# A change to a kernel

A Trainium2 kernel in raw Bass. Each change is traced through the code before it is run; then its result is given, and at the end why.

## The inputs

From the reference program:

~~~python
D_MODEL = 2048
BATCH = 1
SEQ = 256
DEPTH = 1
D_RNN = 2048
N_RNN_BLOCKS = 8
RNN_BLOCK = D_RNN // N_RNN_BLOCKS
CONV_WIDTH = 4
LRU_C = 8.0
N_Q_HEADS = 32
N_KV_HEADS = 4
HEAD_DIM = 64
Q_GROUP = N_Q_HEADS // N_KV_HEADS
WINDOW = 128
ATTN_BLOCK = 128
ROPE_THETA = 10000.0
D_FF = 4 * D_MODEL
RMS_EPS = 1e-6
NEG_INF = -1e30
IN_SPLITS = (D_RNN, D_RNN, N_Q_HEADS * HEAD_DIM, N_KV_HEADS * HEAD_DIM, N_KV_HEADS * HEAD_DIM, D_MODEL, D_MODEL)
IN_OFFSETS = tuple(int(o) for o in np.cumsum(IN_SPLITS)[:-1])
D_IN = int(sum(IN_SPLITS))
Q_CHUNK = 128
A_CONFIGS = ((128, 1), (512, 4), (2048, 16))
N_A_GROUPS = len(A_CONFIGS)
A_HEADS_PER_GROUP = 4
A_HEADS = N_A_GROUPS * A_HEADS_PER_GROUP
A_BLOCK = 128
B_HEADS = 8
MOBA_BLOCK = 256
MOBA_TOPK = 3
C_KV_HEADS = 3
C_GROUP = 4
C_HEADS = C_KV_HEADS * C_GROUP
CMP_STRIDE = 16
CMP_LEN = 2 * CMP_STRIDE
CMP_HIDDEN = 128
SLC_BLOCK = 64
SLC_TOPN = 16
WIN = 512
FORCE_SCORE = 1e9
N_HEADS = A_HEADS + B_HEADS + C_HEADS
def setup_inputs(seed=0):
    out = dict(first_inputs(seed))
    for name, value in second_inputs(seed + 1).items():
        if name != "x":
            out[name + "_2"] = value
    return out
def setup_inputs(seed=0):
    import zlib
    import numpy as np
    out = dict(_drawn_inputs(seed))
    spreads = {}
    factors = {'b_rg_a': 8.0,
     'b_rg_x': 8.0,
     'attn_sinks': 3.353,
     'norm_attn_2': 4.933,
     'conv_b_2': 6.184,
     'norm_mlp_2': 5.65}
    for name, (base, spread) in spreads.items():
        noise = np.random.default_rng([zlib.crc32(name.encode()), seed]).standard_normal(out[name].shape)
        drawn = base * np.exp(spread * noise) if base else spread * noise
        out[name] = __import__('jax').numpy.asarray(drawn.astype(out[name].dtype))
    for name, factor in factors.items():
        out[name] = (out[name] * factor).astype(out[name].dtype)
    return out
~~~

## The kernel

This version passes the check below. Parts that the changes do not touch are left out, as marked.

~~~python
from contextlib import ExitStack
import concourse.bass as bass
import numpy as np
from concourse import mybir
F32 = mybir.dt.float32
F32R = mybir.dt.float32r
I32 = mybir.dt.int32
ALU = mybir.AluOpType
ACT = mybir.ActivationFunctionType
AX = mybir.AxisListType
P = 128
S = 256
D = 2048
NC_D = D // P
EPS = 1e-6
HD = 64
# ... lines 17 to 19 left out
HALF = SUB // 2
# ... lines 21 to 40 left out
for _name, _n, _ in STREAM:
# ... lines 42 to 45 left out
N_PARAM = 0
# ... lines 47 to 57 left out
        self.eng, self.sem, self.base, self.i, self.per, self.k = eng, sem, 0, 0, 0, 0
# ... lines 59 to 85 left out
def program(nc, dram):
    with ExitStack() as ctx:
# ... lines 88 to 100 left out
        w_raw = place("w_raw", [P, 2, SUB * P])
# ... lines 102 to 104 left out
        h2 = place("h2", [P, NC_D, 2, S], F32R)
        h_hi, h_lo = h2[:, :, 0, :], h2[:, :, 1, :]
# ... lines 107 to 170 left out
        par = place("par", [P, N_PARAM])
        const = place("const", [P, N_CONST])
        ones = place("ones", [P, P])
# ... lines 174 to 197 left out
        bias_line = nc.dram_tensor("bias_line", (32, 512), F32, kind="Internal").ap()
        PS = ctx.enter_context(nc.psum_tensor("PS", [P, 8, 512], F32))
        def sem(name):
            return ctx.enter_context(nc.semaphore(name))
# ... lines 202 to 207 stand in the diff
        w_landed = [sem(f"w_landed{s}") for s in range(2)]
        hi_ready = sem("hi_ready")
        lo_ready = sem("lo_ready")
        half_done = sem("half_done")
# ... lines 212 to 222 left out
        raw_hi = sem("raw_hi")
        raw_lo = sem("raw_lo")
# ... lines 225 to 316 left out
        def units_done(u):
            return 4 + 2 * u + 2
        block = ctx.enter_context(nc.Block())
        @block.sync
# ... lines 321 to 328 stand in the diff
            def load(name, lo, hi, subs):
                with sp.Fori(lo, hi) as i:
                    for s in range(2):
                        load_unit(name, i, s, subs)
            def load_bias(buf, e, slot, head):
                base = bias_rows[head]
                for blk, (c0, n) in enumerate([(0, P), (P, S)]):
                    src = bass.AP(base.tensor, base.offset + (S - 1 - P * blk), [[511, P], [1, n]])
                    sp.dma_start(buf[:, slot, c0:c0 + n], src).then_inc(bias_landed[e], 16)
            bias_buf = [bias_a, bias_b]
            def load_biases(job0, head0, slots, t, e):
                sp.wait_ge(s2_read, job0 + 2 * t + e + 1)
                for g in range(slots):
# ... lines 342 to 351 stand in the diff
                if name == "MA":
                    sp.wait_ge(o1_free, 1 + NC_D)
                    sp.dma_start(table[:], dram["table"]).then_inc(late_landed, 16)
                if name == "A2":
                    sp.wait_ge(bias_stored, 512)
                    sp.wait_ge(std_ready, 5)
                    with sp.Fori(0, n // 2) as i:
# ... lines 359 to 377 left out
                elif name == "OA":
                    load_unit(name, 0, 0, subs)
                    with sp.Fori(0, 3) as t:
# ... lines 381 to 386 left out
            for g in range(4):
                own = slice(4 * g, 4 * g + 4)
                sp.wait_ge(x_new, 32 + 4 * g + 4)
                sp.dma_start(dram["out"][:, own, :], qy[:, own, :]).then_inc(out_stored, 16)
            sp.wait_ge(out_stored, 64)
        @block.gpsimd
        def _(pool):
            pool.sem_inc(ss_step, 2)
            pool.wait_ge(x_landed[3], 16)
            pool.dma_start(const[:], dram["const"]).then_inc(small_landed, 16)
            pool.dma_start(pos_i[:], dram["pos"].partition_broadcast(P)).then_inc(small_landed, 16)
            pool.dma_start(sinks[:], dram["sinks"].partition_broadcast(P)).then_inc(small_landed, 16)
# ... lines 399 to 417 left out
            pool.dma_start(mask1[:], dram["mask1"]).then_inc(mask1_landed, 16)
# ... lines 419 to 438 left out
            for norm in range(1, 4):
                if norm % 2:
                    add_squares(norm)
                elif norm == 2:
                    pool.wait_ge(line_stored, 64)
                    for hd in range(32):
                        pool.wait_ge(half_done, units_done(U0["DN0"] + 2 * hd))
# ... lines 446 to 450 left out
            pool.dma_start(cw1[:], dram["cw1"]).then_inc(consts2_landed, 16)
            pool.wait_ge(half_done, units_done(U0["C2"]))
            pool.dma_start(cw2[:], dram["cw2"]).then_inc(consts2_landed, 16)
            pool.dma_start(cpe[:], dram["cpe"]).then_inc(consts2_landed, 16)
            pool.wait_ge(bias_stored, 512)
            pool.dma_start(cmask[:], dram["cmask"]).then_inc(consts2_landed, 16)
# ... lines 457 to 467 left out
            for kv in range(KV_C):
                for uu in range(2):
# ... lines 470 to 475 left out
                    for half in range(2):
                        own, other = slice(HD * half, HD * half + HD), slice(HD - HD * half, P - HD * half)
                        pool.tensor_copy(q2s[own, 1, :], qk2[other, 20 + 2 * kv + uu, :]).then_inc(q2_swapped, 1)
# ... lines 479 to 520 left out
        def _(pe):
            pe.sem_inc(half_done, 4)
# ... lines 523 to 527 left out
            def half_unit(u, s, hf, n, bank, rhs, k0, start, stop, ready=None, wide=True, slot=None, order=None):
                if wide:
                    w0, w1 = ((slot if slot is not None else w2[:, 2 * s + hf])[:, part, :] for part in range(2))
                    pe.wait_ge(hi_ready, 2 * u + hf + 1)
                    for k in range(n):
                        if ready:
                            pe.wait_ge(ready[0], ready[1] + k0 + k + 1)
                        pe.matmul(PS[:, bank, :], w0[:, k * P:(k + 1) * P],
                                  rhs[:, k0 + k].rearrange("p a b -> p (a b)"), start=start and k == 0, stop=False)
                    pe.wait_ge(lo_ready, 4 + 2 * u + hf + 1)
                    for k in range(n):
                        mm = pe.matmul(PS[:, bank, S:2 * S], w1[:, k * P:(k + 1) * P],
                                       rhs[:, k0 + k, 0, :], start=False, stop=stop and k == n - 1)
                    mm.then_inc(half_done, 1)
                else:
                    pe.wait_ge(lo_ready, 4 + 2 * u + hf + 1)
                    order = list(order or range(n))
                    for k in order:
                        if ready:
                            pe.wait_ge(ready[0], ready[1] + k0 + k + 1)
                        w0, w1 = (w[:, 2 * s + hf, k * P:(k + 1) * P] for w in (w_hi, w_lo))
                        r = rhs[:, k0 + k]
                        last = stop and k == order[-1]
                        acc = PS[:, bank, 0:S]
                        pe.matmul(acc, w0, r[:, 0, :], start=start and k == order[0], stop=False)
                        pe.matmul(acc, w0, r[:, 1, :], start=False, stop=False)
# ... lines 554 to 566 stand in the diff
                        mm = pe.matmul(PS[:, bank, S:2 * S], w_lo[:, 2 * s + hf, k * P:(k + 1) * P],
                                       rhs[:, k0 + offs[hf] + k, 0, :], start=False, stop=stop and hf == 1 and k == n1 - 1)
                    mm.then_inc(half_done, 1)
            def first_pair(name, rhs, ready, norm, n_hi, bank):
                u, pair = U0[name], [(0, 0), (1, 1)]
                pe.wait_ge(acc_free, T0[name] + 2)
                def follow(k):
                    if norm is not None:
                        add_square(norm, k)
                    pe.wait_ge(ready[0], ready[1] + k + 1)
                def high(s, hf, k):
                    c = HALF * hf + k
                    pe.matmul(PS[:, bank + s, :], w_hi[:, 2 * s + hf, k * P:(k + 1) * P], rhs[:, c].rearrange("p a b -> p (a b)"),
                              start=c == 0, stop=False)
                def low_part(s, hf, k):
# ... lines 582 to 597 stand in the diff
                    follow(HALF + k)
                    for s in range(2):
                        high(s, 1, k)
                        mm = low_part(s, 1, k)
                mm.then_inc(half_done, 3)
            def first_three(name, rhs, ready, extra, banks):
                u = U0[name]
                pe.wait_ge(acc_free, T0[name] + 2)
                pe.wait_ge(hi_ready, 2 * u + 5)
                pe.wait_ge(lo_ready, 4 + 2 * u + 5)
                for hf in range(2):
                    if hf:
                        pe.wait_ge(hi_ready, 2 * u + 6)
                        pe.wait_ge(lo_ready, 4 + 2 * u + 6)
                    slots = [joint_place(extra, n, hf) for n in range(3)]
                    for k in range(HALF):
                        c = HALF * hf + k
                        pe.wait_ge(ready[0], ready[1] + c + 1)
# ... lines 616 to 620 left out
                    mm.then_inc(half_done, 5 if hf else 1)
            def product_three(name, n, rhs, ready, extra, banks, behind):
                u = U0[name]
                def unit(c, bank, evicted):
                    pe.wait_ge(acc_free, 2 + T0[name] + evicted)
                    half_unit(u + c, c % 2, 0, HALF, bank, rhs, 0, True, False)
                    half_unit(u + c, c % 2, 1, HALF, bank, rhs, HALF, False, True)
                first_three(name, rhs, ready, extra, banks)
# ... lines 629 to 632 left out
                for upto, then in behind:
# ... lines 634 to 638 left out
                    return
                with pe.Fori(done // 2, n // 2) as i:
                    for s in range(2):
                        pe.wait_ge(acc_free, T0[name] + 2 * i + s + 1)
# ... lines 643 to 655 stand in the diff
                            mid(i, s)
                        half_unit(u, s, 1, n1, s, rhs, n0, False, True, follow, wide)
                        if norm == 5 and follow:
# ... lines 659 to 668 stand in the diff
                    pair(i)
            def product2(name, n, rhs, ready, subs=SUB):
                n0, n1 = split_sizes(subs)
                def pair(i):
                    for s in range(2):
                        pe.wait_ge(acc_free, T0[name] + 2 * i + s + 1)
                        for part in range(2):
                            u = U0[name] + 4 * i + 2 * s + part
                            follow = ready if isinstance(i, int) and s == 0 else None
                            if follow:
                                half_unit(u, part, 0, n0, s, rhs, part * subs, part == 0, False, follow)
                                half_unit(u, part, 1, n1, s, rhs, part * subs + n0, False, part == 1, follow)
                            else:
                                whole_unit(u, part, n0, n1, s, rhs, part * subs, part == 0, part == 1)
# ... lines 683 to 685 left out
                if name == "DN1":
                    for k in range(2 * n - 8, 2 * n):
                        s, part = k // 2 % 2, k % 2
                        pe.wait_ge(acc_free, T0[name] + k // 2 + 1)
                        for hf in range(2):
                            half_unit(U0[name] + k, part, hf, HALF, s, rhs, HALF * (2 * part + hf), part + hf == 0, part + hf == 2,
                                      slot=turned(w3c, (k - 26) % 3, hf) if k > 24 else None)
            def pair_v(name, i, first, odd, mid=None):
# ... lines 694 to 699 left out
                for s in range(2):
                    if s and mid:
                        mid()
                    for hf in range(2):
                        pe.wait_ge(lo_ready, 4 + 2 * (U0[name] + 2 * i + s) + hf + 1)
                        for k in range(HALF // 2):
                            w0, w1 = (w[:, 2 * s + hf, k * S:(k + 1) * S] for w in (w_hi, w_lo))
                            c = HALF * s + HALF // 2 * hf + k
                            for th in range(2):
                                acc = PS[:, 5 * odd + th, 0:S]
                                a0, a1 = (a[:, c, th * P:(th + 1) * P] for a in (h_hi, h_lo))
# ... lines 711 to 713 left out
                        mm.then_inc(half_done, 1)
            def sum_features(norm):
                if norm in (0, 2, 4, 5):
# ... lines 717 to 719 left out
                    pe.matmul(PS[:, 7, 0:S], ones[:], sq_sum[:], start=True, stop=True).then_inc(sums_ready, 1)
                    if norm in (2, 5):
                        return
                    for th in range(2):
                        mm = pe.matmul(PS[:, 6, th:th + 1], sq_sum[:, th * P:(th + 1) * P], ones[:, 0:1], start=True, stop=True)
# ... lines 725 to 728 left out
                pe.matmul(PS[:, 7, 0:S], ones[:], sq_sum[:], start=True, stop=False)
                if norm == 1:
                    keep_busy(4, d_hi[:, 0, 0:P], d2[:, 0].rearrange("p a b -> p (a b)"))
                elif norm == 3:
                    keep_busy(4, u_hi[:, 0, 0:P], u2[:, 0].rearrange("p a b -> p (a b)"))
                pe.wait_ge(sq_ready, NC_D * (norm + 1))
                pe.matmul(PS[:, 7, 0:S], ones[:], tmp[1][:, 0:S], start=False, stop=True).then_inc(sums_ready, 1)
            def add_square(norm, c):
                if c == 0:
                    pe.wait_ge(std_ready, norm)
                    pe.wait_ge(ss_step, 2 + NC_D * norm)
                pe.wait_ge(sq_ready, NC_D * norm + c + 1)
                mm = pe.matmul(PS[:, 7, 0:S], ones[:], tmp[c % 2][:, 0:S], start=c == 0, stop=c == NC_D - 1)
                mm.then_inc(ss_step if c < NC_D - 1 else sums_ready, 1)
# ... lines 743 to 750 stand in the diff
                for hx in range(4):
                    s, hf = hx // 2, hx % 2
                    u = U0["RG"] + 2 * bh + s
                    pe.wait_ge(lo_ready, 4 + 2 * u + hf + 1)
# ... lines 755 to 765 left out
                    mm.then_inc(half_done, 1)
# ... lines 767 to 771 left out
            def rotate_mid(i, s):
                if not (isinstance(i, int) and s == 0):
                    rotate(2 * i + s - 1, 1 - s)
            product("Q", 18, h2, mid=rotate_mid, peel=True)
            rotate(17, 1)
            product("Y", 16, h2)
# ... lines 778 to 907 left out
            def scores_c(e):
                own, other = slice(HD * e, HD * e + HD), slice(HD - HD * e, P - HD * e)
# ... lines 910 to 1045 left out
            for h in range(NC_D // 2):
                pe.wait_ge(acc_free, T0["OB"] + max(1, 2 * h))
                pe.wait_ge(lo_ready, 4 + 2 * U0["OB"] + h + 1)
# ... lines 1049 to 1051 left out
                for n, (j, k) in enumerate(steps):
# ... lines 1053 to 1059 left out
                    mm = pe.matmul(acc, w1, h_hi[:, 6 + k, :], start=False, stop=k == SUB_B - 1)
                mm.then_inc(half_done, 1)
            for hx in range(2):
                product(f"FU{hx}", 44, f2, ready=None if hx else (h_ready, 4 + 2 * NC_D),
# ... lines 1064 to 1066 left out
        names = [n for n, _, _ in STREAM]
        subs_of = {n: k for n, _, k in STREAM}
        pairs_of = {n: k // 2 for n, k, _ in STREAM}
# ... lines 1070 to 1087 left out
                link.end(trips)
        @block.scalar
        def _(act):
            link = Link(act, act_link)
# ... lines 1092 to 1098 stand in the diff
                n, off = (n0, 0) if hf == 0 else (n1, n0)
                if hf == 0:
                    act.wait_ge(w_landed[s], 16 * pair + 16)
                act.wait_ge(half_done, 4 * pair + 2 * s + hf + 1)
                act.activation(w_hi[:, 2 * s + hf, 0:n * P], w_raw[:, s, off * P:(off + n) * P], ACT.Copy)\
                    .then_inc(hi_ready, 1)
# ... lines 1105 to 1113 left out
            def unit_part_hi(pair, s, hf, dst, done):
                act.wait_ge(w_landed[s], 16 * pair + 16)
                act.wait_ge(half_done, done)
                act.activation(dst, w_raw[:, s, hf * HALF * P:(hf + 1) * HALF * P], ACT.Copy).then_inc(hi_ready, 1)
# ... lines 1118 to 1132 left out
            def gain_hi(gain, behind):
                for i in range(NC_D // 2):
                    for c in (2 * i, 2 * i + 1):
                        act.wait_ge(x_new, n_x[0] + (2 * i + 2 if i else c + 1))
                        act.activation(h_hi[:, c, :], x[:, c, :], ACT.Identity, scale=pcol(gain, c)).then_inc(h_hi_ready, 1)
                    behind(i)
                n_x[0] += NC_D
            def wide_square(out, k):
                own = slice(4 * k, 4 * k + 4)
                act.activation(out[:, own, :], x[:, own, :], ACT.Square).then_inc(sq_ready, 4)
# ... lines 1143 to 1145 left out
            def branch_gain(gain, c):
                act.activation(qy[:, c, :], qy[:, c, :], ACT.Identity, scale=pcol(gain, c)).then_inc(gain_scaled, 1)
# ... lines 1148 to 1152 left out
            def round_h(gain):
                with act.Fori(0, NC_D // 4) as i:
                    for s in range(4):
                        c = 4 * i + s
                        act.wait_ge(hv_ready, n_hv[0] + c + 1)
                        act.activation(h_hi[:, c, :], tmp[(4, 5, 0, 1)[s]][:, 0:S], ACT.Identity, scale=pcol(gain, c))\
                            .then_inc(h_hi_ready, 1)
                n_hv[0] += NC_D
            def raw_high(k):
                act.wait_ge(x_landed[k], 16)
# ... lines 1163 to 1185 stand in the diff
                act.wait_ge(xr_ready, 2 + c + 1)
                act.activation(d_hi[:, c, :], xr[:, c, :], ACT.Copy).then_inc(xr_hi, 1)
            def x_lower(c, s):
                act.wait_ge(half_done, units_done(U0["X"] + c))
# ... lines 1190 to 1192 left out
            def tap(c, s):
                act.wait_ge(x_scaled, c + 1)
                act.activation(tmp[2 + s][:, 0:S], tmp[s][:, 3:3 + S], ACT.Identity, scale=pcol("conv_w", 4 * c + 3),
                               bias=pcol("conv_b", c)).then_inc(tap_ready, 1)
            def body(i):
                for s in range(2):
                    c, pair = 2 * i + s, U0["X"] // 2 + i
                    x_lower(c, s)
                    half_hi(pair + 1, s, 0, SUB)
                    conv_hi(c - 2)
# ... lines 1203 to 1208 stand in the diff
            act.activation(rstd_tok[:, 0:2], PS[:, 6, 0:2], ACT.Sqrt, bias=eps[:, 0:1], scale=1.0 / D).then_inc(tok_std, 1)
            x_lower(0, 0)
            x_lower(1, 1)
            half_hi(1, 1, 0, SUB)
# ... lines 1213 to 1223 left out
            for bh in range(2):
                for mat in range(2):
                    u, pair = U0["RG"] + 2 * bh + mat, U0["RG"] // 2 + bh
                    for hf in range(2):
                        act.wait_ge(half_done, 4 + 2 * u + hf + 1)
                        for t in range(4):
                            c = 8 * bh + 4 * hf + t
                            bank = 2 + 2 * hf + t // 2
                            ins = act.activation(gates[:, 16 * mat + c, :], PS[:, bank, t % 2 * S:(t % 2 + 1) * S],
                                                 ACT.Sigmoid, bias=pcol("b_rg_x" if mat else "b_rg_a", c))
# ... lines 1234 to 1241 left out
            def rope_in(c, s):
                act.wait_ge(half_done, units_done(U0["Q"] + c))
# ... lines 1244 to 1264 left out
            def y_lower(c, s):
                act.wait_ge(half_done, units_done(U0["Y"] + c))
# ... lines 1267 to 1296 left out
            act.wait_ge(half_done, units_done(U0["V"] + 1))
# ... lines 1298 to 1330 left out
            def body(i, n):
                for s in range(2):
# ... lines 1333 to 1337 left out
                    act.activation(h_hi[:, c, :], qy[:, c, :], ACT.Copy).then_inc(ya_hi, 1)
# ... lines 1339 to 1473 left out
            def values(name, i, odd, col, n=SUB, mid=None):
# ... lines 1475 to 1478 left out
                act.wait_ge(half_done, units_done(U0[name] + 2 * i + 1))
# ... lines 1480 to 1603 left out
            for h in range(NC_D // 2 + 1):
                if h < NC_D // 2:
                    next_hi(U0["OB"] // 2 + h // 4, h // 2 % 2, SUB, h % 2)
                if h:
                    act.wait_ge(acc_free, 2 + T0["OB"] + 2 * h)
                    for c in (2 * h - 2, 2 * h - 1):
                        act.activation(f_hi[:, c, :], x[:, c, :], ACT.Identity, scale=pcol("norm_mlp_2", c)).then_inc(h_hi_ready, 1)
                    if h % 2 == 0:
                        own = slice(2 * h - 4, 2 * h)
                        act.activation(x_sq[:, own, :], x[:, own, :], ACT.Square).then_inc(sq_ready, 4)
            n_sq[0] += NC_D
            n_v = 0
            for hx in range(2):
                name = f"FU{hx}"
                def low_copy(i, s):
                    act.wait_ge(half_done, units_done(U0[name] + 2 * i + s))
# ... lines 1620 to 1645 left out
                if hx == 0:
                    def body(i, n):
                        for s in range(2):
                            pair = U0["FD0"] // 2 + 2 * i + s
                            if not isinstance(i, int) or i + s:
# ... lines 1651 to 1653 left out
                else:
                    act.preload_act_table(ACT.Sqrt)
                    def body(i, n):
                        for s in range(2):
                            pair = U0["FD1"] // 2 + 2 * i + s
                            if not isinstance(i, int) or i + s:
# ... lines 1660 to 1662 left out
                            act.activation(qy[:, 2 * i + s, :], x[:, 2 * i + s, :], ACT.Identity,
                                           scale=pcol("norm_final_2", 2 * i + s)).then_inc(out_scaled, 1)
# ... lines 1665 to 1668 left out
        def _(dve):
            link = Link(dve, dve_link)
            tt, ts, stt = dve.tensor_tensor, dve.tensor_scalar, dve.scalar_tensor_tensor
            dve.memset(ones[:], 1.0)
            dve.memset(eps[:], EPS)
            for credit, n in [(lo_ready, 4), (xr_ready, 2), (lru_pre, 2), (rope_done, 2), (yr_ready, 2), (s1_read, 2),
                              (o1_free, 1), (s2_read, 2), (o2_free, 1), (u_ready, 2), (h_ready, 4)]:
                dve.sem_inc(credit, n)
# ... lines 1677 to 1682 stand in the diff
            tt(lam[:, 1, :], lam[:, 0, :], lm, ALU.min).then_inc(lam_exp_in, 1)
            def half_lo(pair, s, hf, subs):
                n0, n1 = split_sizes(subs)
                n, off = (n0, 0) if hf == 0 else (n1, n0)
                slot = 2 * s + hf
                dve.wait_ge(hi_ready, 4 * pair + 2 * s + hf + 1)
                tt(w_lo[:, slot, 0:n * P], w_raw[:, s, off * P:(off + n) * P],
                   w_hi[:, slot, 0:n * P].bitcast(F32), ALU.subtract).then_inc(lo_ready, 1)
# ... lines 1691 to 1705 left out
            def normalise(gain, mid=None):
# ... lines 1707 to 1712 left out
                def lo(p, b):
                    for s in range(2):
                        c = 2 * p + s
                        dve.wait_ge(h_hi_ready, n_h[0] + c + 1)
                        stt(h_lo[:, c, :], tmp[bufs[b] + s][:, 0:S], pcol(gain, c), h_hi[:, c, :].bitcast(F32),
                            ALU.mult, ALU.subtract).then_inc(h_ready, 1)
# ... lines 1719 to 1738 left out
            def add_branch(next_gain=None):
                inverse_deviation()
                def scaled(p):
                    dve.wait_ge(gain_scaled, n_b[0] + 2 * p + 2)
                    own = bass.ds(2 * p, 2)
                    tt(qy[:, own, :], qy[:, own, :], rstd_twice, ALU.mult).then_inc(branch_scaled, 2)
                def add(p):
                    dve.wait_ge(branch_scaled, n_b[0] + 2 * p + 2)
                    own = bass.ds(2 * p, 2)
                    tt(x[:, own, :], x[:, own, :], qy[:, own, :], ALU.add).then_inc(x_new, 2)
# ... lines 1749 to 1760 left out
                else:
# ... lines 1762 to 1767 left out
                    gain_lo(0, h_lo, h_hi, next_gain)
                    add(1)
                    gain_lo(1, h_lo, h_hi, next_gain)
# ... lines 1771 to 1780 left out
                    n_h[0] += NC_D
                if not next_gain:
                    with dve.Fori(0, NC_D // 2 - 1) as p:
                        scaled(p + 1)
# ... lines 1785 to 1803 stand in the diff
            link(tt(x_sq[:, 0:4, :], x_sq[:, 0:4, :], x_sq[:, 4:8, :], ALU.add))
            dve.wait_ge(sq_ready, 12)
            link(tt(x_sq[:, 0:4, :], x_sq[:, 0:4, :], x_sq[:, 8:12, :], ALU.add))
            dve.wait_ge(sq_ready, 16)
# ... lines 1808 to 1810 left out
            def conv_lo(c):
                dve.wait_ge(xr_hi, c + 1)
                tt(d_lo[:, c, :], xr[:, c, :], d_hi[:, c, :].bitcast(F32), ALU.subtract).then_inc(xr_lo, 1)
            def join_halves(c, s):
                dve.wait_ge(x_low, c + 1)
                pad = tmp[s][:, 3:3 + S]
                bank = s if not isinstance(c, int) or c > 1 else 2 + s
# ... lines 1818 to 1822 left out
            def conv_w(c, k):
                return pcol("conv_w", 4 * c + k)
            def body(i):
                for s in range(2):
# ... lines 1827 to 1830 left out
                    tap2 = link.mark(stt(t2, pad[:, 2:2 + S], conv_w(c - 1, 2), t2, ALU.mult, ALU.add))
# ... lines 1832 to 1834 left out
                    tap1 = link.mark(stt(t2, pad[:, 1:1 + S], conv_w(c - 1, 1), t2, ALU.mult, ALU.add))
# ... lines 1836 to 1838 left out
                    stt(xr[:, c - 1, :], pad[:, 0:S], conv_w(c - 1, 0), t2, ALU.mult, ALU.add).then_inc(xr_ready, 1)
# ... lines 1840 to 1854 left out
            stt(xr[:, 0, :], tmp[0][:, 0:S], conv_w(0, 0), tmp[2][:, 0:S], ALU.mult, ALU.add).then_inc(xr_ready, 1)
# ... lines 1856 to 1866 left out
            stt(xr[:, 15, :], tmp[1][:, 0:S], conv_w(15, 0), last_t, ALU.mult, ALU.add).then_inc(xr_ready, 1)
# ... lines 1868 to 1912 left out
            def log_decay(c):
                r = gates[:, c, :]
                stt(r, r, sp8[:, bass.ds(c, 1)], is_reset[:], ALU.mult, ALU.add).then_inc(lru_log, 1)
            def gated_x(c):
                tt(gates[:, NC_D + c, :], gates[:, NC_D + c, :], xr[:, c, :], ALU.mult)
            def decay(c, s):
                dve.wait_ge(lru_act, c + 1)
                stt(gates[:, c, :], a_sq[:, c, :], 1.0, tmp[4 + s][:, 0:S], ALU.add, ALU.mult).then_inc(lru_pre, 1)
# ... lines 1921 to 1968 left out
            def y_part(c, s):
                dve.wait_ge(y_hi, c + 1)
                tt(d_lo[:, c, :], tmp[4 + s][:, 0:S], d_hi[:, c, :].bitcast(F32), ALU.subtract).then_inc(y_lo, 1)
# ... lines 1972 to 2044 left out
            for gp in range(2):
                def body(i):
                    tile = 8 * gp + i
                    pair = U0["G"] // 2 + tile
                    def gate(e):
                        dve.wait_ge(half_done, units_done(U0["G"] + 2 * tile + e))
# ... lines 2051 to 2070 left out
            def scale_gates(p):
                dve.wait_ge(acc_free, 2 + T0["MR"])
                own = bass.ds(2 * p, 2)
                tt(gates[:, own, :], gates[:, own, :], windows(rstd_g, 0, P, 0, [[0, 2], [1, S]]), ALU.mult)                    .then_inc(gate_scaled, 2)
            scale_gates(0)
            def body(i, n):
                for s in range(2):
# ... lines 2078 to 2082 left out
                    tt(h_lo[:, c, :], qy[:, c, :], h_hi[:, c, :].bitcast(F32), ALU.subtract).then_inc(ya_lo, 1)
                    dve.wait_ge(sg_ready, c + 1)
                    dve.wait_ge(half_done, units_done(U0["MR"] + c))
# ... lines 2086 to 2089 left out
            def mix_part(c, s):
                dve.wait_ge(mix_hi, c + 1)
                tt(d_lo[:, c, :], tmp[4 + s][:, 0:S], d_hi[:, c, :].bitcast(F32), ALU.subtract).then_inc(mix_lo, 1)
            def body(i, n):
                for s in range(2):
# ... lines 2095 to 2099 left out
                    dve.wait_ge(half_done, units_done(U0["MA"] + c))
# ... lines 2101 to 2110 left out
            def body(i, n):
                for s in range(2):
                    c = 2 * i + s
                    next_lo(U0["O"] // 2 + i, s, n)
                    dve.wait_ge(half_done, units_done(U0["O"] + c))
# ... lines 2116 to 2118 left out
            def joint_lo(name, c, hf, extra):
                pair, s = U0[name] // 2 + c // 2, c % 2
                hi, lo = (joint_place(extra, c, hf)[:, part, :] for part in range(2))
                dve.wait_ge(hi_ready, 4 * pair + 2 * s + hf + 1)
                tt(lo, w_raw[:, s, hf * HALF * P:(hf + 1) * HALF * P], hi.bitcast(F32), ALU.subtract).then_inc(lo_ready, 1)
            def last_of_o(c):
                dve.wait_ge(half_done, units_done(U0["O"] + c))
# ... lines 2126 to 2140 left out
            for hx in range(2):
                def up_part(c, s):
                    dve.wait_ge(u_hi_ready, n_u + c + 1)
                    tt(u_lo[:, c, :], tmp[4 + s][:, 0:S], u_hi[:, c, :].bitcast(F32), ALU.subtract).then_inc(u_ready, 1)
                def merge_up(c, s, bank):
                    dve.wait_ge(half_done, units_done(U0[f"UP{hx}"] + c))
                    merge(tmp[s][:, 0:S], bank).then_inc(acc_free, 1)
                def relu_square(c, s):
                    dve.wait_ge(acc_free, 2 + T0[f"UP{hx}"] + c + 1)
                    stt(tmp[4 + s][:, 0:S], tmp[s][:, 0:S], 0.0, tmp[s][:, 0:S], ALU.max, ALU.mult).then_inc(relu_ready, 1)
# ... lines 2151 to 2162 left out
                if hx == 0:
                    pair = U0["UP0"] // 2
                    joint_lo("UP0", 3, 0, (w3u, w4u))
                    dve.wait_ge(half_done, units_done(U0["UP0"] + 2))
# ... lines 2167 to 2199 left out
                def body(i, n):
                    for s in range(2):
# ... lines 2202 to 2205 left out
                        dve.wait_ge(half_done, units_done(2 * pair + 1))
# ... lines 2207 to 2219 left out
                for c in range(12, NC_D):
# ... lines 2221 to 2224 left out
                    dve.wait_ge(half_done, units_done(2 * pair + 1))
# ... lines 2226 to 2236 left out
            def project(name, i, s, n, out):
                next_lo(U0[name] // 2 + i, s, n)
                dve.wait_ge(half_done, units_done(U0[name] + 2 * i + s))
                merge(out, s).then_inc(acc_free, 1)
            def merge_c2(c, bank):
                dve.wait_ge(half_done, units_done(U0["C2"] + c))
# ... lines 2243 to 2250 left out
            dve.wait_ge(half_done, units_done(U0["C2"] + 2))
# ... lines 2252 to 2337 left out
            def tile_c(t, more):
                for e in range(2):
# ... lines 2340 to 2346 left out
                    dve.wait_ge(half_done, units_done(U0["A2"] + k))
# ... lines 2348 to 2354 left out
            dve.wait_ge(half_done, units_done(U0["B2"] + 6))
# ... lines 2356 to 2396 left out
            def join(name, c, bank):
                dve.wait_ge(half_done, 4 + 2 * U0[name] + c + 1)
# ... lines 2399 to 2414 left out
            def out_b(t):
                dve.wait_ge(o2_hi, 12 + t + 1)
                out_lo(h_lo[:, 6 + t, :], h_hi[:, 6 + t, :], 7, 0).then_inc(o2_free, 1)
# ... lines 2418 to 2443 left out
            for h in range(NC_D // 2):
                next_lo(U0["OB"] // 2 + h // 4, h // 2 % 2, SUB, h % 2)
                dve.wait_ge(half_done, 4 + 2 * U0["OB"] + h + 1)
                own = slice(2 * h, 2 * h + 2)
                tt(x[:, own, :], PS[:, 2 * (h % 2):2 * (h % 2) + 2, 0:S], x[:, own, :], ALU.add).then_inc(acc_free, 2)
# ... lines 2449 to 2461 left out
            def join_x(name):
                def body(i, n):
                    for s in range(2):
# ... lines 2465 to 2469 left out
                        dve.wait_ge(half_done, units_done(2 * pair + 1))
# ... lines 2471 to 2474 left out
            for hx in range(2):
# ... lines 2476 to 2479 left out
                def hidden_lo(i):
                    dve.wait_ge(u_hi_ready, 2 * FF1_H + n_v + i + 1)
                    tt(u_lo[:, i, :], tmp[2][:, 0:S], u_hi[:, i, :].bitcast(F32), ALU.subtract).then_inc(u_ready, 1)
# ... lines 2483 to 2518 left out
            for g in range(4):
                own = slice(4 * g, 4 * g + 4)
                tt(qy[:, own, :], qy[:, own, :], windows(tmp[3], 0, P, 0, [[0, 4], [1, S]]), ALU.mult).then_inc(x_new, 4)
# ... lines 2522 to 2534 left out
def kernel(**inputs):
# ... lines 2536 to 2611 left out
    dram = {k: nc.dram_tensor(f"in_{k}", v.shape, mybir.dt.from_np(v.dtype), kind="ExternalInput").ap()
            for k, v in arrays.items()}
    dram["out"] = nc.dram_tensor("out", (P, NC_D, S), F32, kind="ExternalOutput").ap()
# ... lines 2615 to 2618 left out
~~~

## The check

Each version is built for the chip and then run in the instruction-level simulator with its race detector on. The run must end, and the outputs must be finite and agree with the reference within bounds. A version can fail by a data race, a semaphore race, a deadlock, NaN or inf, wrong values, a read of memory that it has not written, or a refusal by the build. The simulator fills memory that was never written with NaN and refuses most reads of bytes that still belong to an earlier tile. The race detector takes semaphore waits and drains, with what follows from them, as order. Queue order serves between TensorE's matmuls and transposes, except in the row-tile case below; on another engine it does not order a compute instruction's write after an earlier compute instruction's read, whatever the distance. It also counts as data races, when nothing orders them, two engines on one PSUM bank and 32-partition quadrant, reads included; two matmuls from different row tiles of one tiling mode into one bank and quadrant; and two Pool instructions in which different Q7 cores both read or both write the same 16 partitions, the cores being counted from each operand's start partition. A wait on an engine's compute instruction covers its earlier compute instructions. Most reads of SBUF or PSUM bytes last written under another tensor's name are refused, padding included.

## Change 1, to the kernel above

~~~diff
--- before.py
+++ after.py
@@ -202,6 +202,8 @@
         def pcol(name, c, width=1):
             return par[:, bass.ds(PARAM_COLS[name] + c, width)]
         par_landed = sem("par_landed")
+        gain_landed = sem("gain_landed")
+        w_first = [sem(f"w_first{s}") for s in range(2)]
         small_landed = sem("small_landed")
         x_landed = [sem(f"x_landed{k}") for k in range(4)]
         late_landed = sem("late_landed")
@@ -321,8 +323,17 @@
         def _(sp):
             def load_x(k):
                 sp.dma_start(x[:, 4 * k:4 * k + 4, :], dram["xt"][:, 4 * k:4 * k + 4, :]).then_inc(x_landed[k], 16)
+            def load_first(s, hf):
+                own = slice(hf * HALF * P, (hf + 1) * HALF * P)
+                sp.dma_start(w_raw[:, s, own], dram["w_X"][s][:, own]).then_inc((w_landed if hf else w_first)[s], 16)
             load_x(0)
+            load_first(0, 0)
             load_x(1)
+            load_first(1, 0)
+            load_first(0, 1)
+            load_first(1, 1)
+            load_x(2)
+            load_x(3)
             def load_unit(name, i, s, subs):
                 sp.wait_ge(lo_ready, 2 * U0[name] + 2 + 4 * i + 2 * s)
                 sp.dma_start(w_raw[:, s, 0:subs * P], dram["w_" + name][2 * i + s]).then_inc(w_landed[s], 16)
@@ -342,10 +353,6 @@
                     load_bias(bias_buf[e], e, g, head0 + 4 * g + 2 * t + e)
             for name, n, subs in STREAM:
                 if name == "X":
-                    for s in range(2):
-                        sp.dma_start(w_raw[:, s, :], dram["w_X"][s]).then_inc(w_landed[s], 16)
-                    load_x(2)
-                    load_x(3)
                     sp.wait_ge(lo_ready, 4 + 3)
                     load(name, 1, n // 2, subs)
                     continue
@@ -554,13 +561,15 @@
                         mm = pe.matmul(acc, w1, r[:, 0, :], start=False, stop=last)
                     if stop or len(order) == n:
                         mm.then_inc(half_done, 1)
-            def whole_unit(u, s, n0, n1, bank, rhs, k0, start, stop):
+            def whole_unit(u, s, n0, n1, bank, rhs, k0, start, stop, between=None):
                 sizes, offs = (n0, n1), (0, n0)
                 for hf in range(2):
                     pe.wait_ge(hi_ready, 2 * u + hf + 1)
                     for k in range(sizes[hf]):
                         pe.matmul(PS[:, bank, :], w_hi[:, 2 * s + hf, k * P:(k + 1) * P],
                                   rhs[:, k0 + offs[hf] + k].rearrange("p a b -> p (a b)"), start=start and hf + k == 0, stop=False)
+                if between:
+                    between()
                 for hf in range(2):
                     pe.wait_ge(lo_ready, 4 + 2 * u + hf + 1)
                     for k in range(sizes[hf]):
@@ -582,16 +591,17 @@
                     c = HALF * hf + k
                     return pe.matmul(PS[:, bank + s, S:2 * S], w_lo[:, 2 * s + hf, k * P:(k + 1) * P], rhs[:, c, 0, :],
                                      start=False, stop=c == NC_D - 1)
-                pe.wait_ge(hi_ready, 2 * u + n_hi)
-                for k in range(HALF):
-                    follow(k)
-                    for s in range(2):
+                for s in range(2):
+                    pe.wait_ge(hi_ready, 2 * u + s + 1)
+                    for k in range(HALF):
+                        if s == 0:
+                            follow(k)
                         high(s, 0, k)
-                pe.wait_ge(lo_ready, 4 + 2 * u + n_hi)
-                for s in range(2):
+                    pe.wait_ge(lo_ready, 4 + 2 * u + s + 1)
                     for k in range(HALF):
                         mm = low_part(s, 0, k)
-                mm.then_inc(half_done, 1)
+                    if s == 0:
+                        mm.then_inc(half_done, 1)
                 pe.wait_ge(hi_ready, 2 * u + 4)
                 pe.wait_ge(lo_ready, 4 + 2 * u + 4)
                 for k in range(HALF):
@@ -643,13 +653,13 @@
                         whole_unit(u + 2 * i + s, s, HALF, HALF, s, rhs, 0, True, True)
             def product(name, n, rhs, mid=None, peel=False, subs=SUB, ready=None, norm=None, first=0, wide=True, joint=0, behind=None, bank=0):
                 n0, n1 = split_sizes(subs)
-                def pair(i, fresh=False):
+                def pair(i, fresh=False, between=None):
                     for s in range(2):
                         u = U0[name] + 2 * i + s
-                        follow = ready if isinstance(i, int) and s == 0 else None
+                        follow = ready if isinstance(i, int) and s == 0 and not fresh else None
                         pe.wait_ge(acc_free, T0[name] + 2 * i + s + (0 if norm == 5 and follow else 1) - 2 * fresh)
                         if mid is None and not follow:
-                            whole_unit(u, s, n0, n1, s, rhs, 0, True, True)
+                            whole_unit(u, s, n0, n1, s, rhs, 0, True, True, between if s == 0 else None)
                             continue
                         half_unit(u, s, 0, n0, s, rhs, 0, True, False, follow, wide)
                         if mid is not None:
@@ -659,10 +669,8 @@
                             sum_features(norm)
                 if joint:
                     first_pair(name, rhs, ready, norm, n_hi=joint, bank=bank)
-                    if behind:
-                        behind()
                     if bank:
-                        pair(1, fresh=True)
+                        pair(1, fresh=True, between=behind)
                 elif peel or ready:
                     pair(0)
                 with pe.Fori(2 if bank else 1 if peel or ready else first, n // 2) as i:
@@ -743,8 +751,8 @@
             def keep_busy(n, a, b):
                 for _ in range(n):
                     pe.matmul(PS[:, 6, :], a, b, start=True, stop=True)
-            pe.wait_ge(raw_lo, 1)
-            keep_busy(20, h_hi[:, 0, 0:P], h2[:, 0].rearrange("p a b -> p (a b)"))
+            for _ in range(20):
+                pe.matmul(PS[:, 6, 0:P], ones[:], ones[:], start=True, stop=True)
             product("X", 16, h2, ready=(raw_lo, 0), behind=lambda: sum_features(0), joint=2, bank=2)
             with pe.Fori(0, 2) as bh:
                 pe.wait_ge(xr_lo, 8 * bh + 8)
@@ -1092,7 +1100,8 @@
             act.sem_inc(acc_free, 2)
             act.sem_inc(rg_evac, 2)
             act.sem_inc(pt1_ready, 2)
-            act.dma_start(par[:], dram["par"]).then_inc(par_landed, 16)
+            act.dma_start(par[:, 0:NC_D], dram["par"][:, 0:NC_D]).then_inc(gain_landed, 16)
+            act.dma_start(par[:, NC_D:N_PARAM], dram["par"][:, NC_D:N_PARAM]).then_inc(par_landed, 16)
             act.wait_ge(setup_done, 1)
             def half_hi(pair, s, hf, subs):
                 n0, n1 = split_sizes(subs)
@@ -1163,23 +1172,23 @@
                 for c in range(4 * k, 4 * k + 4):
                     act.activation(h_hi[:, c, :], x[:, c, :], ACT.Identity, scale=pcol("norm_mix_pre", c)).then_inc(raw_hi, 1)
             def first_weights_hi(s, hf):
-                act.wait_ge(w_landed[s], 16)
+                act.wait_ge((w_landed if hf else w_first)[s], 16)
                 act.activation(w_hi[:, 2 * s + hf, :], w_raw[:, s, hf * HALF * P:(hf + 1) * HALF * P], ACT.Copy)\
                     .then_inc(hi_ready, 1)
             def x_square(k):
                 own = slice(4 * k, 4 * k + 4)
                 act.activation(x_sq[:, own, :], x[:, own, :], ACT.Square).then_inc(sq_ready, 4)
             act.preload_act_table(ACT.Sqrt)
-            act.wait_ge(par_landed, 16)
+            act.wait_ge(gain_landed, 16)
             raw_high(0)
+            first_weights_hi(0, 0)
             raw_high(1)
-            first_weights_hi(0, 0)
-            x_square(0)
             for s, hf in ((1, 0), (0, 1), (1, 1)):
                 first_weights_hi(s, hf)
             raw_high(2)
             raw_high(3)
-            for k in range(1, 4):
+            act.wait_ge(par_landed, 16)
+            for k in range(3):
                 x_square(k)
             n_sq[0] += NC_D
             def conv_hi(c):
@@ -1203,6 +1212,7 @@
                     half_hi(pair + 1, s, 1, SUB)
                     tap(c, s)
             half_hi(1, 0, 0, SUB)
+            x_square(3)
             half_hi(1, 0, 1, SUB)
             deviation()
             act.wait_ge(tok_sums, 1)
@@ -1677,6 +1687,13 @@
             link(dve.memset(tmp[0][:, 0:3], 0.0))
             link(dve.memset(tmp[1][:, 0:3], 0.0))
             dve.sem_inc(setup_done, 1)
+            def raw_lower(c):
+                dve.wait_ge(raw_hi, c + 1)
+                stt(h_lo[:, c, :], x[:, c, :], pcol("norm_mix_pre", c), h_hi[:, c, :].bitcast(F32),
+                    ALU.mult, ALU.subtract).then_inc(raw_lo, 1)
+            dve.wait_ge(gain_landed, 16)
+            for c in range(4):
+                raw_lower(c)
             dve.wait_ge(par_landed, 16)
             lm = pcol("lru_lambda", 0, NC_D)
             link(ts(lam[:, 0, :], lm, -1.0, None, ALU.mult))
@@ -1785,19 +1802,15 @@
                         add(p)
                     add(NC_D // 2 - 1)
                 n_b[0] += NC_D
-            def raw_lower(c):
-                dve.wait_ge(raw_hi, c + 1)
-                stt(h_lo[:, c, :], x[:, c, :], pcol("norm_mix_pre", c), h_hi[:, c, :].bitcast(F32),
-                    ALU.mult, ALU.subtract).then_inc(raw_lo, 1)
             def first_weights(s, hf):
                 dve.wait_ge(hi_ready, 2 * hf + s + 1)
                 tt(w_lo[:, 2 * s + hf, :], w_raw[:, s, hf * HALF * P:(hf + 1) * HALF * P],
                    w_hi[:, 2 * s + hf, :].bitcast(F32), ALU.subtract).then_inc(lo_ready, 1)
-            for c in range(8):
+            first_weights(0, 0)
+            for c in range(4, 8):
                 raw_lower(c)
-            for hf in range(2):
-                for s in range(2):
-                    first_weights(s, hf)
+            for s, hf in ((1, 0), (0, 1), (1, 1)):
+                first_weights(s, hf)
             for c in range(8, NC_D):
                 raw_lower(c)
             dve.wait_ge(sq_ready, 8)
~~~

### Trace

1. Hunks in order.
- New semaphores `gain_landed` and `w_first[0..1]`.
- SP: unit 0 and 1 weights of X load as halves. hf=0 raises `w_first[s]`, hf=1 raises `w_landed[s]`. x chunks 2 and 3 move up, and the old loads leave the X branch.
- `whole_unit` takes `between`, called between its high and low passes.
- `first_pair`: the first half runs unit by unit, waits `2*u+s+1` and `4+2*u+s+1`, and the increment follows s=0.
- `product`: no `follow` when `fresh`; `behind` goes into `pair(1)`.
- Warm-up: `ones` by `ones` into PS bank 6, and `pe.wait_ge(raw_lo, 1)` goes.
- ACT: `par` comes in two DMAs; casts and squares are reordered; `x_square(3)` follows `half_hi(1, 0, 0, SUB)`.
- DVE: `raw_lower` 0..3 precede the lambda work; `first_weights(0, 0)` precedes `raw_lower` 4..7.

2. Weight loads. `own` covers HALF*P columns on both sides, so shapes agree, and the halves are disjoint and cover the row. Can pair 1 overwrite bytes still read? SP waits `lo_ready >= 4 + 3`. DVE's order is (0,0), (1,0), (0,1), (1,1), so 7 means both halves of slot 0 were subtracted, each after its cast. `load_unit` for s=1 waits 2+4+2 = 8 (X being first in the stream), so both halves of slot 1 are done. That closes it.

3. Semaphore values. `first_weights_hi` waits 16 on `w_first[s]` for hf=0 and on `w_landed[s]` for hf=1. Each has one DMA in flight at that value. The next increment of `w_landed[0]` is pair 1's, issued after lo 7, hence after ACT's wait for 16. `half_hi(1,0,0)` waits 32, which is 16 from the hf=1 half plus 16 from pair 1. The Trainium skill's DMA page warns that two DMAs in flight on one semaphore can meet a wait early; here they are never in flight together.

4. Casts against PE. ACT raises `hi_ready` as (0,0)=1, (1,0)=2, (0,1)=3, (1,1)=4. DVE waits `2*hf+s+1` = 1, 2, 3, 4 in that order and raises `lo_ready` to 5, 6, 7, 8. PE in `first_pair` with u=0: s=0 waits 1 and 5, s=1 waits 2 and 6, the second half waits 4 and 8. Every slot read is the slot counted.

Would another caller using natural order (0,0), (0,1), (1,0) break s=1? No other `joint=` argument is printed. FU's call is partly left out, but the `norm == 5 and follow` lines belong to the pair path. The printed lines show no second caller.

5. `half_done`. It starts at 4; unit 0's first half makes 5, the end adds 3 to 8. Consumers for pair 1 wait `4+2*s+hf+1` = 5, 6, 7, 8. Value 5 frees slot 0 only; its high and low matmuls are both before the incrementing one, and matmuls complete in program order. Slot 2 is freed at 7, reached only by the final +3. Total per pair is still 4.

6. Accumulation. Bank 2 gets `start` at c=0, s=0; bank 3 at c=0, s=1. Low parts use `start=False` on S:2S after the 512-column high pass. The groups sit in different banks, so no `first_mm` clears the other. `follow(k)` runs for k=0..7 during s=0 and for 8..15 in the second half, so all `raw_lo` counts are met before `pair(1)`; dropping `follow` there loses no order. `whole_unit` raises `half_done` once per half, as did `half_unit`.

7. Is there a cycle around `x_square(3)`? ACT reaches it after `half_hi(1,0,0)`, which needs `half_done` 5 and `w_landed[0]` 32. The first needs `raw_lo` 8 and `lo_ready` 5: DVE does lower 0..3, lambda, (0,0), lower 4..7. The second needs lo 7, which DVE issues next. DVE then runs lower 8..15 (raw_hi 16 comes from ACT before its squares), then waits 8, 12 and 16 on `sq_ready`. Nothing on the path to 16 needs DVE beyond that point. ACT's own path waits only on DMAs.

8. `between` is `sum_features(0)`, after unit 2's high pass. That pass needs hi 5 and 6. The sixth is `half_hi(1,0,1)`, right after `x_square(3)` and before `deviation()`, and needs `half_done` 6, reached by `first_pair`'s end. So ACT does not wait for sums before giving PE its high weights. The sums need DVE's `sq_sum`, which needs squares 16. Unit 2's low pass may come later on DVE without holding up the sums. The sums use banks 6 and 7, while unit 2's open group is in bank 0. Acyclic.

9. The `par` split. ACT's `raw_high` and DVE's `raw_lower` wait `gain_landed` and read `pcol("norm_mix_pre", c)`. Is that column range 0..15? The table that fills `PARAM_COLS` is left out (47 to 57). The slice 0:NC_D has exactly the gain's width; nothing printed contradicts it. Other columns: DVE's lambda reads after `par_landed`, and ACT waits it before any tap. The two DMAs have disjoint destinations and one semaphore each.

10. DVE order on x: `raw_lower(c)` waits `raw_hi` c+1, which ACT raises after its `x_landed` wait and its cast. h_lo is written before PE's count. Lambda sits later, but ACT's printed chain up to the casts does not wait on `lam_exp_in`.

11. Warm-up. `ones` is F32 in SBUF, [128,128]; output is 128 fp32 columns of bank 6, legal and inside one bank. Who orders PE's read after `dve.memset(ones[:], 1.0)`? Formerly `raw_lo` 1 did. DVE raises `setup_done` behind two linked memsets, and ACT waits on it. Whether PE waits it lies in lines 523 to 527, which are left out. The printed lines show the producer's signal, not PE's wait. If it were absent, the result would be a data race or an unwritten read at once. This stays the open risk, and it cannot be closed from the print.

12. Bank 6 afterwards: the token sums of `sum_features(0)` start on PE too, so queue order serves, and ACT reads `PS[:, 6, 0:2]` only after `tok_sums`.

13. Weighing. All counted semaphores, slots and banks agree, and no cycle appears. The riskiest new access is the matmul reading `ones`; the line that would close it is a PE wait on `dve.sem_inc(setup_done, 1)`, in the left-out head of the PE block. Second is the column of `norm_mix_pre`. With neither shown to fail, the forecast is a pass; the likeliest failure instead is a data race on `ones`.

Verdict before the run: it passes the check (chance of passing: 69 in 100).

### Result

The version passed the check. It also gave the right result on a Trainium2 chip.

## Why change 1 passed

A near version deadlocked:

~~~text
DeadlockException: Deadlock detected!
simulate(): machine quiescent with 43 timeline(s) still parked — deadlock:
  core 0 I-1002: parked on SemWait { wait: SyncWait { sync_type: semaphore, id: 161, ant_name: Some("yr_ready"), wait_mode: sem_ge_imm, wait_value: Some(18), wait_reg: None }, receive_overhead_ns: 8 }
  core 0 I-12150: parked on SemWait { wait: SyncWait { sync_type: semaphore, id: 122, ant_name: Some("std_ready"), wait_mode: sem_ge_imm, wait_value: Some(1), wait_reg: None }, receive_overhead_ns: 7 }
[cut]
~~~

From that version to this one:

~~~diff
--- before.py
+++ after.py
@@ -657,5 +657,5 @@
                     for s in range(2):
                         u = U0[name] + 2 * i + s
-                        follow = ready if isinstance(i, int) and s == 0 else None
+                        follow = ready if isinstance(i, int) and s == 0 and not fresh else None
                         pe.wait_ge(acc_free, T0[name] + 2 * i + s + (0 if norm == 5 and follow else 1) - 2 * fresh)
                         if mid is None and not follow:
~~~

The change moves `sum_features(0)` from a direct `behind()` call into `pair(1, fresh=True, between=behind)`. The call can now be lost. `pair` hands `between` only to `whole_unit`, and only for s == 0, behind `if mid is None and not follow:`. If `follow` is set, s = 0 takes `half_unit`, which has no `between`, and s = 1 passes None.

The X call has `ready=(raw_lo, 0)`, and i = 1 is an int. Without `and not fresh`, `follow` would therefore be `ready` at s = 0. With it, `follow` is None and `whole_unit` calls `between()` once. This rule comes from the code.

The near version lacks only `and not fresh`, so `sum_features(0)` is never issued on TensorE and its `sums_ready` increment never comes. The message shows an instruction parked on `std_ready` at 1, likely waiting for the first norm's deviation; another is parked on `yr_ready` at 18. The step from the missing sums to `std_ready` passes through left-out lines, so that link is likely. The wait on `yr_ready` is likely downstream.

Dropping `follow` loses no wait: `first_pair` already waits for all sixteen `raw_lo` counts. In the kernel before the change, `behind()` was called under `if behind:`, whatever `follow` was, and that protected the sums.

The trace in hindsight. The forecast was right, but the central risk was passed over. Step 6 shows that dropping `follow` loses no order, and step 8 traces the sums after unit 2's high pass. Neither tests whether `between` is reached at all, which `and not fresh` decides.

Step 7 is false in "ACT's own path waits only on DMAs": the printed path also has `act.wait_ge(setup_done, 1)`, raised by DVE, and the `half_done` wait in `half_hi`. Its finding of no cycle stands.

Step 9 (column of `norm_mix_pre`) and step 11 (order of `ones` before the warm-up) rested on left-out lines. The pass settles both for the simulator: no race and no unwritten read was reported. The separate chip run gave the right result.

To carry over. When a direct call becomes a callback passed down one branch, evaluate that branch's condition with the actual arguments of the call and confirm that the callback runs exactly once. Here the increment that later waits depend on sits inside it.
